# A change to a kernel

A Trainium2 kernel in raw Bass. Each change is traced through the code before it is run; then its result is given, and at the end why.

## The inputs

From the reference program:

~~~python
D_MODEL = 2048
BATCH = 1
SEQ = 512
DEPTH = 1
CHUNK = 64
CONV_DIM = D_MODEL // 2
CONV_WIDTH = 31
N_Q_HEADS = 16
N_KV_HEADS = 2
HEAD_DIM = 64
Q_DIM = N_Q_HEADS * HEAD_DIM
KV_DIM = N_KV_HEADS * HEAD_DIM
WINDOW = 128
WINDOW_CHUNKS = WINDOW // CHUNK
BAND = WINDOW_CHUNKS * CHUNK
N_BRANCHES = 2
IN_DIM = 2 * CONV_DIM + Q_DIM + 2 * KV_DIM + N_BRANCHES * D_MODEL
PEER_HEADS = 8
PEER_KEY_DIM = 256
PEER_HALF = PEER_KEY_DIM // 2
N_KEYS = 128
N_EXPERTS = N_KEYS * N_KEYS
PEER_TOPK = 16
PEER_BLOCK = 128
RMS_EPS = 1e-6
LN_EPS = 1e-5
NEG_INF = -1e30
kernel_name = "hybrid_conv_swa_sink_peer_block"
_drawn_inputs = setup_inputs
def setup_inputs(seed: int = 0) -> dict:
    key = jax.random.key(seed)
    ks = jax.random.split(key, 20)
    f32 = jnp.float32
    L = DEPTH
    def nrm(k, shape, scale):
        return jax.random.normal(k, shape, f32) * scale
    return {
        "x": jax.random.normal(ks[0], (BATCH, SEQ, D_MODEL), f32),
        "norm_mix_g": 1.0 + nrm(ks[1], (L, D_MODEL), 0.01),
        "w_in": nrm(ks[2], (L, D_MODEL, IN_DIM), D_MODEL ** -0.5),
        "conv_dw_w": nrm(ks[3], (L, CONV_WIDTH, CONV_DIM), CONV_WIDTH ** -0.5),
        "conv_dw_b": nrm(ks[4], (L, CONV_DIM), 0.01),
        "conv_ln_g": 1.0 + nrm(ks[5], (L, CONV_DIM), 0.01),
        "conv_ln_b": nrm(ks[6], (L, CONV_DIM), 0.01),
        "w_conv_out": nrm(ks[7], (L, CONV_DIM, D_MODEL), CONV_DIM ** -0.5),
        "attn_sinks": nrm(ks[8], (L, N_Q_HEADS), 0.5),
        "w_attn_out": nrm(ks[9], (L, Q_DIM, D_MODEL), Q_DIM ** -0.5),
        "w_out": nrm(ks[10], (L, D_MODEL, D_MODEL), D_MODEL ** -0.5),
        "norm_ffn_g": 1.0 + nrm(ks[11], (L, D_MODEL), 0.01),
        "peer_w_q": nrm(ks[12], (L, D_MODEL, PEER_HEADS * PEER_KEY_DIM), D_MODEL ** -0.5),
        "peer_sub_keys": nrm(ks[13], (L, PEER_HEADS, 2, N_KEYS, PEER_HALF), PEER_HALF ** -0.5),
        "peer_u": nrm(ks[14], (L, N_EXPERTS, D_MODEL), D_MODEL ** -0.5),
        "peer_v": nrm(ks[15], (L, N_EXPERTS, D_MODEL), (PEER_HEADS * PEER_TOPK) ** -0.5),
        "final_norm_g": 1.0 + nrm(ks[16], (D_MODEL,), 0.01),
    }
def setup_inputs(seed=0):
    import zlib
    import numpy as np
    out = dict(_drawn_inputs(seed))
    spreads = {}
    factors = {'norm_mix_g': 8.0,
     'conv_dw_b': 42.258,
     'conv_ln_g': 64.0,
     'conv_ln_b': 64.0,
     'attn_sinks': 8.0,
     'norm_ffn_g': 64.0,
     'final_norm_g': 33.669}
    for name, (base, spread) in spreads.items():
        noise = np.random.default_rng([zlib.crc32(name.encode()), seed]).standard_normal(out[name].shape)
        drawn = base * np.exp(spread * noise) if base else spread * noise
        out[name] = __import__('jax').numpy.asarray(drawn.astype(out[name].dtype))
    for name, factor in factors.items():
        out[name] = (out[name] * factor).astype(out[name].dtype)
    return out
~~~

## The kernel

This version passes the check below. Parts that the changes do not touch are left out, as marked.

~~~python
from contextlib import ExitStack
import numpy as np
import concourse.bass as bass
from concourse import mybir
F32 = mybir.dt.float32
F32R = mybir.dt.float32r
U32 = mybir.dt.uint32
I32 = mybir.dt.int32
ALU = mybir.AluOpType
ACT = mybir.ActivationFunctionType
AX = mybir.AxisListType
P = 128
T = 512
TB = T // P
D = 2048
KD = D // P
CONV = 1024
CC = CONV // P
TAPS = 31
PAD = TAPS - 1
NQ, NKV, HD = 16, 2, 64
QDIM = NQ * HD
# ... lines 23 to 27 left out
PH = 8
NK = 128
TOPK = 16
HK = PH * TOPK
RMS_EPS = 1e-6
LN_EPS = 1e-5
MASKED = -3.0e38
UK, UC = 8, 256
# ... lines 36 to 41 stand in the diff
U_KV = U_Q + 8
U_GLU = U_KV + 2
U_MIX = U_GLU + 16
# ... lines 45 to 53 stand in the diff
    steps = [
        ("xT", [4, 4, 4, 4, 1, 0, 0, 0], [4, 4, 4, 4, 1, 0, 0, 0]),
        ("q", [2, 2, 2, 2, 0, 0, 0, 0], [0] * 8),
# ... lines 57 to 71 left out
        FREE[name], FULL[name] = list(free), list(full)
        free = [a + b for a, b in zip(free, given_back)]
        full = [a + b for a, b in zip(full, filled)]
_count_banks()
def build(nc, x, norm_mix_g, w_in, conv_dw_w, conv_dw_b, conv_ln_g, conv_ln_b, w_conv_out, attn_sinks,
          w_attn_out, w_out, norm_ffn_g, peer_w_q, peer_sub_keys, peer_u, peer_v, final_norm_g, out):
    ctx = ExitStack()
    with ctx:
        def sb(name, shape, dt=F32, stack=ctx):
            return stack.enter_context(nc.sbuf_tensor(name, shape, dt))
        def sem(name):
            return ctx.enter_context(nc.semaphore(name))
        ident = sb("ident", [P, P])
        lnmean = sb("lnmean", [P, P])
        negdist = sb("negdist", [P, 2 * P])
        disti = sb("disti", [P, 2 * P], I32)
        vecs = sb("vecs", [P, 56 + 8 * TAPS])
        sinks = sb("sinks", [P, NQ])
        stat = sb("stat", [P, 16])
# ... lines 91 to 96 stand in the diff
        g1T, g2T = vecs[:, 0:16], vecs[:, 40:56]
        cbT, lgT, lbT = vecs[:, 16:24], vecs[:, 24:32], vecs[:, 32:40]
        cwT = vecs[:, 56:56 + 8 * TAPS].rearrange("p (t c) -> p t c", c=CC)
        xhf = XH[:, :, :].rearrange("p m n -> p (m n)")
        mixT = xhf.rearrange("p (k t) -> p k t", t=T)
# ... lines 102 to 105 left out
        uT = B[:, 0:CC * (T + PAD)].rearrange("p (c t) -> p c t", c=CC)
        OT = B[:, CC * (T + PAD):].rearrange("p (c t) -> p c t", t=T)
# ... lines 108 to 123 left out
        rstd = G[:, 4864:5376]
        sq = G[:, 5376:6400].rearrange("p (b t) -> p b t", b=2)
        vrows = G[:, 5376:5760].rearrange("p (r n) -> p r n", n=P)
# ... lines 127 to 132 stand in the diff
        sc = G[:, 3072:3584].rearrange("p (m n) -> p m n", m=TB)
        topv = G[:, 4096:5120].rearrange("p (m i k) -> p m i k", m=TB, i=2 * PH)
        topi = G[:, 5120:6144].rearrange("p (m i k) -> p m i k", m=TB, i=2 * PH)
        bestv = G[:, 3584:3648].rearrange("p (m k) -> p m k", m=TB)
        besti = G[:, 3648:3712].bitcast(U32).rearrange("p (m k) -> p m k", m=TB)
        early = ExitStack()
        aTh = sb("aTh", [P, KD, T], F32R, early)
        aTl = sb("aTl", [P, KD, T], F32R, early)
        Wh = sb("Wh", [P, 2, UK, UC], F32R, early)
        Wl = sb("Wl", [P, 2, UK, UC], F32R, early)
        raw = sb("raw", [P, 2, UK, UC], F32, early)
# ... lines 144 to 150 left out
        PS = ctx.enter_context(nc.psum_tensor("PS", [P, 8, T], F32))
        xn_ps = PS[:, 0:4, :].rearrange("p b t -> p (b t)")
        y_ps = PS[:, 4:8, :].rearrange("p b t -> p (b t)")
        w_loaded = [sem("w_loaded0"), sem("w_loaded1")]
        hi_done, lo_done = sem("hi_done"), sem("lo_done")
        halves = sem("halves")
        full = [sem(f"bank_full{b}") for b in range(8)]
        free = [sem(f"bank_free{b}") for b in range(8)]
        x_loaded = [sem(f"x_loaded{m}") for m in range(TB)]
        consts_loaded, keys_loaded, x_reloaded = (sem(n) for n in ("consts_loaded", "keys_loaded", "x_reloaded"))
        pool_const, dve_const = sem("pool_const"), sem("dve_const")
        squares_done, meansq_done, std_done, inv_done, norm_done = (
# ... lines 163 to 170 stand in the diff
        mix_ready = sem("mix_ready")
        rank_step, head_step, gate_step, sub_ready, gexp_done, idx_ready = (
            sem(n) for n in ("rank_step", "head_step", "gate_step", "sub_ready", "gexp_done", "idx_ready"))
        staged = sem("staged")
        gathered = [sem(f"gathered{s}") for s in range(RING)]
        tile_used = sem("tile_used")
# ... lines 177 to 182 left out
        def _(sp):
# ... lines 184 to 198 left out
            def load(src, k0, c0, slot):
                sp.nop(nofuse=True)
                view = src[k0 * P:(k0 + UK) * P, :].rearrange("(k p) n -> p k n", p=P)
# ... lines 202 to 209 left out
            for u in range(2):
                sp.wait_ge(lo_done, U_KV + u - 1)
                load(w_in[0], u * UK, K0, u)
            with sp.Fori(0, 4) as g:
                for u in range(4):
                    sp.wait_ge(lo_done, g * 4 + (U_GLU + u - 1))
# ... lines 216 to 247 stand in the diff
                sp.wait_ge(out_ready, m + 1)
                sp.dma_start(ot[:, bass.ds(m, 1), :], XH[:, bass.ds(m, 1), :]).then_inc(stored, 16)
            sp.wait_ge(stored, 16 * TB)
        @block.gpsimd
        def _(pool):
# ... lines 253 to 293 left out
        def _(act):
            for m in range(TB):
                act.wait_ge(x_loaded[m], 16)
                act.activation(aTl[:, 4 * m:4 * m + 4, :].rearrange("p k t -> p (k t)"), XH[:, m, :], ACT.Square,
# ... lines 298 to 306 stand in the diff
            for k in range(KD):
                act.wait_ge(full[k % 4], k // 4 + 1)
                act.activation(aTh[:, k, :], PS[:, k % 4, :], ACT.Copy, scale=g1T[:, k:k + 1]).then_inc(aT_hi, 1)
            def hi(n, slot, loads, first=False):
                act.wait_ge(w_loaded[slot], loads)
                if not first:
                    act.wait_ge(halves, n * 2 - 2)
# ... lines 314 to 320 stand in the diff
                    hi(n, n % 2, 16 * (n // 2 + 1), n < 2)
                    if u % 2:
                        act.wait_ge(halves, 2 * n)
                        for b in range(2):
                            act.activation(qT[:, it * 4 + u // 2 * 2 + b, :], PS[:, u // 2 * 2 + b, :], ACT.Copy,
                                           scale=HD ** -0.5).then_inc(free[u // 2 * 2 + b], 1)
# ... lines 327 to 374 left out
                o_copy(2)
                pt_copy(3)
                o_copy(3)
# ... lines 378 to 384 stand in the diff
                def sigmoids(first_bank, u):
                    act.wait_ge(halves, g * 12 + 2 * (n0 + u + 1))
                    for b in (first_bank, first_bank + 1):
                        act.activation(sig[:, b, :], PS[:, b, :], ACT.Sigmoid).then_inc(free[b], 1)
                mix_hi(1)
                mix_hi(2)
                if ln:
                    act.wait_ge(full[4], FULL["ln"][4] + 1)
                    act.activation(mu, PS[:, 4, :], ACT.Copy).then_inc(free[4], 1)
                    for c in range(CC):
                        act.wait_ge(centred, c + 1)
                        if c >= 2:
                            act.wait_ge(sq_used, c - 1)
                        act.activation(sq[:, c % 2, :], uT[:, c, 0:T], ACT.Square).then_inc(squared, 1)
                act.wait_ge(mix_ready, g * 4 + (4 * MIX_IT * branch + 1))
                sigmoids(0, 1)
                mix_hi(3)
# ... lines 402 to 421 stand in the diff
                for u in range(4):
                    hi4(it, U_OUT, u + 1)
# ... lines 424 to 429 stand in the diff
                               ACT.Copy).then_inc(free[b], 1)
            for m in range(TB):
                act.wait_ge(squares_done, TB + m)
# ... lines 433 to 441 stand in the diff
                        for b in range(2):
                            last_bank = 6 + b if u == 1 else 4 + b
# ... lines 444 to 452 stand in the diff
            def experts(m, last):
                act.wait_ge(y_cleared, m + 1)
                act.activation(hact[:, :], hid[:, :], ACT.Gelu_apprx_tanh).then_inc(gelu_done, 1)
                if not last:
# ... lines 457 to 467 left out
        def _(pe):
# ... lines 469 to 472 left out
            for j in range(2):
                ins = pe.transpose(PS[:, 4, 56 + j * half:56 + (j + 1) * half], vrows[0:half, 1 + j, :], ident[0:half, 0:half])
            ins.then_inc(full[4], 1)
            def to_xT(src, phase):
                for k in range(KD):
                    if FREE[phase][k % 4] + k // 4:
                        pe.wait_ge(free[k % 4], FREE[phase][k % 4] + k // 4)
                    for m in range(TB):
                        ins = pe.transpose(PS[:, k % 4, m * P:(m + 1) * P], src[:, m, k * P:(k + 1) * P], ident[:, :])
# ... lines 482 to 493 stand in the diff
                for b in range(2):
                    pe.wait_ge(free[bank + b], it + FREE[phase][bank + b])
                unit(split, 0, bank, True, False, 0)
                unit(split + 1, 1, bank, False, True, UK)
# ... lines 498 to 502 left out
            for g in range(NKV):
                pe.wait_ge(free[2 + g], FREE["kdup"][2 + g])
                for b in range(2):
                    ins = pe.matmul(PS[b * HD:(b + 1) * HD, 2 + g, :], ident[:, g * HD:(g + 1) * HD], kvT[:, 0, :],
# ... lines 507 to 512 left out
            def glu_attn(g, first):
# ... lines 514 to 563 left out
                unit(g * 4 + (U_GLU + 4), 1, 2, False, True, UK)
                for hg in (2, 3):
                    transposes(hg)
                    pv(hg)
            glu_attn(0, True)
# ... lines 569 to 578 stand in the diff
                    pe.wait_ge(free[5], FREE["ln"][5])
# ... lines 580 to 603 stand in the diff
            mix(1, 0, "mixB", True)
            with pe.Fori(1, MIX_IT) as g:
# ... lines 606 to 612 stand in the diff
                        if u % 2 == 0:
                            pe.wait_ge(free[bank], it + FREE["out"][bank])
                        for k in range(UK):
                            for j, (a, w) in enumerate(((aTh, Wh), (aTl, Wh), (aTh, Wl))):
                                ins = pe.matmul(PS[:, bank, 0:UC], a[:, (u % 2) * UK + k, m * P:(m + 1) * P],
# ... lines 618 to 625 left out
            for b in range(4, 8):
                for i in range(4):
                    ins = pe.transpose(PS[:, b, i * P:(i + 1) * P], skraw[:, 4 * (b - 4) + i, :], ident[:, :])
                ins.then_inc(full[b], 1)
            def scores(it, gg):
                for b in range(2):
                    bank = 4 + 2 * gg + b
                    pe.wait_ge(free[bank], it + FREE["pq"][bank])
                    pe.wait_ge(free[2 * gg + b], it + (FREE["pq"][2 * gg + b] + 1))
                    for m in range(TB):
                        ins = pe.matmul(PS[:, bank, m * P:(m + 1) * P], qchunk[:, b, m * P:(m + 1) * P],
                                        skT[:, bass.ds(it * 4 + (2 * gg + b), 1), :].rearrange("p a n -> p (a n)"),
                                        start=True, stop=True)
                    ins.then_inc(full[bank], 1)
# ... lines 640 to 654 stand in the diff
            scores(3, 1)
        @block.vector
        def _(v):
# ... lines 658 to 672 left out
            consts.did(v.scalar_tensor_tensor(out=negdist[:, :], in0=negdist[:, :], scalar=-1.0, in1=negdist[:, :],
                                              op0=ALU.mult, op1=ALU.min))
            consts.wait()
            consts.did(v.memset(negdist[0:CHUNK, 0:CHUNK], MASKED))
            consts.did(v.memset(negdist[0:CHUNK, 3 * CHUNK:], MASKED))
            consts.did(v.memset(negdist[CHUNK:, 0:2 * CHUNK], MASKED))
# ... lines 679 to 701 stand in the diff
                for n in range(a, b):
                    k, j = n // 2, n % 2
                    tap, c = TAPS - 1 - k, bass.ds(g * 2 + j, 1)
                    src, w = one(uT[:, c, tap:tap + T]), cwT[:, tap, c]
                    if k == 0:
                        v.wait_ge(glu_done, g * 2 + (j + 1))
                    v.wait_ge(conv_step, g * (2 * TAPS) + max(n, 1))
                    if k == 0:
                        v.tensor_scalar(acc[:, j, :], src, w, cbT[:, c], ALU.mult, ALU.add).then_inc(conv_step, 1)
                    else:
                        v.scalar_tensor_tensor(out=one(uT[:, c, 0:T]) if k == TAPS - 1 else acc[:, j, :], in0=src,
# ... lines 713 to 719 stand in the diff
            def glu_attn(g, first, base):
                lo_ = P if first else 0
                steps = Steps(attn_step, base)
                def score(hg):
                    b = hg % 2
                    s_max, s_neg, _, s_sub, _, _ = (soft[:, b, j, :] for j in range(6))
                    if not (first and hg < 2):
                        v.wait_ge(full[7], g * 4 + (FULL["attn"][7] + hg - 1))
                    for i in range(HG):
                        bank, at = 4 + i % 2, (i // 2) * 2 * P
                        if i < 2:
                            v.wait_ge(full[bank], g * 4 + (FULL["attn"][bank] + hg + 1))
                        ins = v.scalar_tensor_tensor(out=Sc[:, b, i, lo_:], in0=negdist[:, lo_:],
# ... lines 733 to 773 left out
                for b in range(2):
                    v.wait_ge(free[b], g + (FREE["glu"][b] + 1))
                    v.tensor_tensor(uT[:, bass.ds(g * 2 + b, 1), PAD:].rearrange("p a t -> p (a t)"),
                                    PS[:, 2 + b, :], glusig[:, b, :], ALU.mult).then_inc(free[2 + b], 1)
                for b in range(2):
                    v.wait_ge(free[2 + b], g + (FREE["glu"][2 + b] + 1))
                    v.sem_inc(glu_done, 1)
                return steps.n
# ... lines 782 to 793 stand in the diff
                            v.tensor_tensor(uT[:, c, 0:T], uT[:, c, 0:T], mu, ALU.subtract).then_inc(centred, 1)
                    if ln and u == 2:
                        v.wait_ge(sq_used, CC)
                        v.tensor_scalar(rstd, PS[:, 5, :], LN_EPS, None, ALU.add).then_inc(free[5], 1)
                    if ln and u == 3:
                        v.wait_ge(lnstd_done, 1)
                        steps = Steps(ln_step)
                        steps.did(v.reciprocal(rstd, rstd))
# ... lines 802 to 839 stand in the diff
                        for m in range(TB):
                            bank = 4 * (u // 2) + m
                            h = XH[:, m, bass.ds(it * 2 * UC + (u // 2) * UC, UC)]
                            v.tensor_tensor(h, PS[:, bank, 0:UC], h, ALU.add).then_inc(free[bank], 1)
            for k in range(KD):
                v.wait_ge(aT_hi, KD + 4 + k + 1)
# ... lines 846 to 851 stand in the diff
            v.reciprocal(stat[:, 12:16], stat[:, 8:12]).then_inc(inv_done, 1)
            v.wait_ge(inv_done, 2)
            def rank(it, j, blocks=range(TB), base=None):
                bank = 4 + j
                i = it * 4 + j
                b0, b1 = blocks[0], blocks[-1] + 1
                steps = Steps(rank_step, it * (4 * RANK_STEPS) + RANK_STEPS * j if base is None else base)
                v.wait_ge(full[bank], it + (FULL["pq"][bank] + 1))
                v.nop(nofuse=True)
                def src(m):
                    return PS[:, bank, m * NK:(m + 1) * NK]
                for m in blocks:
                    steps.did(v.max(bestv[:, m, 0:8], src(m)))
                steps.wait()
                for m in blocks:
                    steps.did(v.max_index(besti[:, m, 0:8], bestv[:, m, 0:8], src(m)))
                for m in blocks:
                    steps.did(v.match_replace(sc[:, m, :], bestv[:, m, 0:8], src(m), MASKED))
                steps.wait()
                v.sem_inc(free[bank], 1)
                for m in blocks:
                    steps.did(v.max(bestv[:, m, 8:16], sc[:, m, :]))
                steps.wait()
                for m in blocks:
                    steps.did(v.max_index(besti[:, m, 8:16], bestv[:, m, 8:16], sc[:, m, :]))
                steps.wait()
                steps.did(v.tensor_tensor(topv[:, b0:b1, bass.ds(i, 1), :].rearrange("p m a k -> p m (a k)"), bestv[:, b0:b1, :],
                                          stat[:, 12 + b0:12 + b1].unsqueeze(2).to_broadcast([P, b1 - b0, TOPK]), ALU.mult))
                steps.did(v.tensor_copy(topi[:, b0:b1, bass.ds(i, 1), :].rearrange("p m a k -> p m (a k)"), besti[:, b0:b1, :]))
                steps.wait()
                return steps.base + steps.n
            def choose(m, h):
                steps = Steps(head_step, m * (PH * HEAD_STEPS) + h * HEAD_STEPS)
                one, two = bass.ds(m, 1), bass.ds(h * 2, 2)
                tv, ti = (t[:, one, two, :].rearrange("p a s k -> p (a s) k") for t in (topv, topi))
                steps.did(v.tensor_tensor(cand, tv[:, 0, :].unsqueeze(2).to_broadcast([P, TOPK, TOPK]),
                                          tv[:, 1, :].unsqueeze(1).to_broadcast([P, TOPK, TOPK]), ALU.add))
                steps.wait()
                sums = cand.rearrange("p a b -> p (a b)")
                steps.did(v.max(sumv[:, 0:8], sums))
                steps.wait()
                steps.did(v.max_index(sumi[:, 0:8], sumv[:, 0:8], sums))
                steps.did(v.match_replace(cand2, sumv[:, 0:8], sums, MASKED))
                steps.wait()
                steps.did(v.max(sumv[:, 8:16], cand2))
                steps.wait()
                steps.did(v.max_index(sumi[:, 8:16], sumv[:, 8:16], cand2))
                steps.did(v.tensor_copy(tops[:, bass.ds(h, 1), :].rearrange("p a k -> p (a k)"), sumv))
                steps.wait()
                steps.did(v.tensor_scalar(sump[:, 0, :], sumi, 4, None, ALU.logical_shift_right))
                steps.did(v.tensor_scalar(sump[:, 1, :], sumi, TOPK - 1, None, ALU.bitwise_and))
                steps.wait()
                steps.did(v.tensor_copy(sumf, sump))
                steps.wait()
                steps.did(v.tensor_tensor(pick, sumf.unsqueeze(3).to_broadcast([P, 2, TOPK, TOPK]),
                                          iota16[:, :].unsqueeze(1).unsqueeze(1).to_broadcast([P, 2, TOPK, TOPK]), ALU.is_equal))
                steps.wait()
                steps.did(v.tensor_tensor(pick, pick, ti.unsqueeze(2).to_broadcast([P, 2, TOPK, TOPK]), ALU.mult))
                steps.wait()
                steps.did(v.tensor_reduce(isel, pick, AX.X, ALU.add))
                steps.wait()
                steps.did(v.scalar_tensor_tensor(out=idx[:, one, bass.ds(h * TOPK, TOPK)].rearrange("p a k -> p (a k)"),
                                                 in0=isel[:, 0, :], scalar=float(NK), in1=isel[:, 1, :],
                                                 op0=ALU.mult, op1=ALU.add))
                steps.wait()
                v.sem_inc(idx_ready, 1)
                assert steps.n == HEAD_STEPS
# ... lines 919 to 924 left out
            def gate_norm(m):
# ... lines 926 to 931 left out
                steps.did(v.tensor_tensor(gates[:, :].rearrange("p (h k) -> p h k", h=PH), tops,
                                          rs[:, 1, :].unsqueeze(2).to_broadcast([P, PH, TOPK]), ALU.mult))
# ... lines 934 to 941 stand in the diff
                        if u == 1:
                            rank(it - 1, 2)
# ... lines 944 to 963 stand in the diff
                 .then_inc(xn_in_psum, 1)
            def add_v(m, r, tiles):
                for n in range(tiles):
                    s = n % RING
                    v.wait_ge(gathered[s], m * (32 * (HK // RING)) + r * (2 * tiles) + 16 * (HK // RING + 1 + n // RING))
# ... lines 969 to 971 left out
            def experts(m, last):
# ... lines 973 to 998 left out
                v.tensor_tensor(hm, y_ps, hm, ALU.add).then_inc(y_added, 1)
                v.wait_ge(fin_sq, m + 1)
                mean_square(stat[:, 0:1], stat[:, 1:2]).then_inc(fin_ms, 1)
                v.wait_ge(fin_std, m + 1)
                v.reciprocal(stat[:, 3:4], stat[:, 2:3]).then_inc(fin_step, 1)
# ... lines 1004 to 1013 stand in the diff
    return nc
_INS = ["x", "norm_mix_g", "w_in", "conv_dw_w", "conv_dw_b", "conv_ln_g", "conv_ln_b", "w_conv_out", "attn_sinks",
        "w_attn_out", "w_out", "norm_ffn_g", "peer_w_q", "peer_sub_keys", "peer_u", "peer_v", "final_norm_g"]
def kernel(**inputs):
# ... lines 1018 to 1025 left out
    shape = arrays["in_x"].shape
# ... lines 1027 to 1030 left out
~~~

## The check

Each version is built for the chip and then run in the instruction-level simulator with its race detector on. The run must end, and the outputs must be finite and agree with the reference within bounds. A version can fail by a data race, a semaphore race, a deadlock, NaN or inf, wrong values, a read of memory that it has not written, or a refusal by the build. The simulator fills memory that was never written with NaN and refuses most reads of bytes that still belong to an earlier tile. The race detector takes semaphore waits and drains, with what follows from them, as order. Queue order serves between TensorE's matmuls and transposes, except in the row-tile case below; on another engine it does not order a compute instruction's write after an earlier compute instruction's read, whatever the distance. It also counts as data races, when nothing orders them, two engines on one PSUM bank and 32-partition quadrant, reads included; two matmuls from different row tiles of one tiling mode into one bank and quadrant; and two Pool instructions in which different Q7 cores both read or both write the same 16 partitions, the cores being counted from each operand's start partition. A wait on an engine's compute instruction covers its earlier compute instructions. Most reads of SBUF or PSUM bytes last written under another tensor's name are refused, padding included.

## Change 1, to the kernel above

~~~diff
--- before.py
+++ after.py
@@ -36,6 +36,7 @@
 RING = 8
 RANK_STEPS = 5 * TB + 2
 HEAD_STEPS = 14
+CONV_AT = (0, 12, 24, 36, 46, 54, 2 * TAPS)
 HG = 4
 SLOPES = [float(np.float32(np.power(np.float32(2.0), np.float32(-8.0 * (h + 1) / NQ)))) for h in range(NQ)]
 U_Q = 0
@@ -45,9 +46,6 @@
 MIX_IT = D // (2 * UC)
 U_OUT = U_MIX + 2 * 6 * MIX_IT
 U_PQ = U_OUT + 16
-S_MIX = U_MIX
-S_OUT = S_MIX + 2 * 4 * MIX_IT
-S_PQ = S_OUT + 16
 FREE, FULL = {}, {}
 def _count_banks():
     free, full = [0] * 8, [0] * 8
@@ -91,6 +89,11 @@
         soft = sb("soft", [P, 2, 6, HG])
         iota16i = sb("iota16i", [P, TOPK], I32)
         iota16 = sb("iota16", [P, TOPK])
+        parts = ExitStack()
+        XHr = sb("XHr", [P, TB, D], F32R, parts)
+        Br = sb("Br", [P, CC * (T + PAD) + QDIM // P * T], F32R, parts)
+        Gr = sb("Gr", [P, 6400], F32R, parts)
+        parts.close()
         XH = sb("XH", [P, TB, D])
         B = sb("B", [P, CC * (T + PAD) + QDIM // P * T])
         G = sb("G", [P, 6400])
@@ -127,6 +130,11 @@
         kvT = G[:, 4352:5376].rearrange("p (b t) -> p b t", b=2)
         sig = G[:, 0:2048].rearrange("p (b t) -> p b t", t=T)
         glusig = sq
+        OT_hi = [(0, Gr[:, 2048:3072].rearrange("p (c t) -> p c t", t=T)),
+                 (2, Gr[:, 4352:6400].rearrange("p (c t) -> p c t", t=T)),
+                 (6, XHr[:, TB - 1, D - 2 * T:].rearrange("p (c t) -> p c t", t=T))]
+        OT_lo = uT_hi = Br[:, CC * (T + PAD):].rearrange("p (c t) -> p c t", t=T)
+        uT_lo = Br[:, 0:CC * (T + PAD)].rearrange("p (c t) -> p c t", c=CC)
         skT = G[:, 0:2048].rearrange("p (i n) -> p i n", n=NK)
         skraw = G[:, 2048:4096].rearrange("p (i d) -> p i d", d=P)
         qchunk = G[:, 2048:3072].rearrange("p (b t) -> p b t", b=2)
@@ -163,8 +171,9 @@
             sem(n) for n in ("squares_done", "meansq_done", "std_done", "inv_done", "norm_done"))
         aT_hi, aT_lo = sem("aT_hi"), sem("aT_lo")
         glu_done, conv_step = sem("glu_done"), sem("conv_step")
-        centred, squared, sq_used, var_ready, lnstd_done, ln_step, u_ready = (
-            sem(n) for n in ("centred", "squared", "sq_used", "var_ready", "lnstd_done", "ln_step", "u_ready"))
+        centred, squared, sq_used, var_ready, lnstd_done, ln_step = (
+            sem(n) for n in ("centred", "squared", "sq_used", "var_ready", "lnstd_done", "ln_step"))
+        silu_done, out_hi, out_lo = sem("silu_done"), sem("out_hi"), sem("out_lo")
         blk_staged = sem("blk_staged")
         attn_step, negmax_ready, exp_done, p_ready = (
             sem(n) for n in ("attn_step", "negmax_ready", "exp_done", "p_ready"))
@@ -216,32 +225,27 @@
                     load(w_in[0], (u % 2) * UK, g * UC + (CONV if u < 2 else 0), u % 2)
             for branch, gate0, w_branch in ((0, G0 + D, w_attn_out), (1, G0, w_conv_out)):
                 with sp.Fori(0, MIX_IT) as g:
-                    n0, s0 = U_MIX + 6 * MIX_IT * branch, S_MIX + 4 * MIX_IT * branch
+                    n0 = U_MIX + 6 * MIX_IT * branch
                     for u in range(6):
-                        if u < 2:
-                            sp.wait_ge(halves, g * 12 + 2 * (n0 + u - 1))
-                        else:
-                            sp.wait_ge(lo_done, g * 4 + (s0 + u - 1))
+                        sp.wait_ge(lo_done, g * 6 + (n0 + u - 1))
                         if u < 4:
                             load(w_in[0], (u % 2) * UK, g * 2 * UC + (gate0 + u // 2 * UC), u % 2)
                         else:
                             load(w_branch[0], 0, g * 2 * UC + (u % 2) * UC, u % 2)
-            def out_units(it, first):
+            def out_units(it):
                 for u in range(4):
-                    if first and u < 2:
-                        sp.wait_ge(halves, 2 * (U_OUT + u - 1))
-                    else:
-                        sp.wait_ge(lo_done, it * 4 + (S_OUT + u - 1))
+                    sp.wait_ge(lo_done, it * 4 + (U_OUT + u - 1))
                     load(w_out[0], (u % 2) * UK, it * 2 * UC + (u // 2) * UC, u % 2)
-            out_units(0, True)
+            out_units(0)
+            sp.wait_ge(halves, 2 * U_OUT)
             sp.dma_start(g2b, norm_ffn_g[0:1, :].to_broadcast([P, D])).then_inc(keys_loaded, 16)
             sp.dma_start(gfin, final_norm_g.rearrange("(a n) -> a n", a=1).to_broadcast([P, D])).then_inc(keys_loaded, 16)
             with sp.Fori(1, 4) as it:
-                out_units(it, False)
+                out_units(it)
             sp.dma_start(skraw, peer_sub_keys[0].rearrange("h s n d -> n (h s) d")).then_inc(keys_loaded, 16)
             with sp.Fori(0, 4) as it:
                 for u in range(4):
-                    sp.wait_ge(lo_done, it * 4 + (S_PQ + u - 1))
+                    sp.wait_ge(lo_done, it * 4 + (U_PQ + u - 1))
                     load(peer_w_q[0], (u % 2) * UK, it * 2 * UC + (u // 2) * UC, u % 2)
             ot = out[0].rearrange("(m p) n -> p m n", p=P)
             with sp.Fori(0, TB) as m:
@@ -298,9 +302,10 @@
                                accum_out=stat[:, m:m + 1]).then_inc(squares_done, 1)
             act.wait_ge(meansq_done, 1)
             act.activation(stat[:, 8:12], stat[:, 4:8], ACT.Sqrt).then_inc(std_done, 1)
+            act.wait_ge(w_loaded[0], 16)
+            act.activation(Wh[:, 0, :, :], raw[:, 0, :, :], ACT.Copy).then_inc(hi_done, 1)
             act.wait_ge(inv_done, 1)
-            for m in (2, 3):
-                act.activation(XH[:, m, :], XH[:, m, :], ACT.Copy, scale=stat[:, 12 + m:13 + m]).then_inc(norm_done, 1)
+            act.activation(XH[:, 3, :], XH[:, 3, :], ACT.Copy, scale=stat[:, 15:16]).then_inc(norm_done, 1)
             act.wait_ge(full[4], 1)
             act.activation(vecs[:, :], PS[:, 4, 0:56 + 8 * TAPS], ACT.Copy).then_inc(free[4], 1)
             act.wait_ge(free[4], 1)
@@ -314,7 +319,6 @@
                 act.activation(Wh[:, slot, :, :], raw[:, slot, :, :], ACT.Copy).then_inc(hi_done, 1)
             def hi4(it, base, u):
                 hi(it * 4 + (base + u), u % 2, it * 32 + 16 * ((base + u) // 2 + 1))
-            hi(0, 0, 16, True)
             for it in range(2):
                 for u in range(4):
                     n = it * 4 + u + 1
@@ -378,7 +382,13 @@
             glu_attn(0, True)
             with act.Fori(1, 4) as g:
                 glu_attn(g, False)
-            def mix(branch, g, ln):
+            act.wait_ge(glu_done, CC)
+            act.wait_ge(free[6], FREE["mixA"][6])
+            for k0, view in OT_hi:
+                act.activation(view, OT[:, k0:k0 + view.shape[1], :], ACT.Copy).then_inc(out_hi, 1)
+            def mix_to_aT(k):
+                act.activation(aTh[:, 4 * k:4 * k + 4, :], mixT[:, 4 * k:4 * k + 4, :], ACT.Copy).then_inc(aT_hi, 1)
+            def mix(branch, g, ln, last):
                 n0 = U_MIX + 6 * MIX_IT * branch
                 def mix_hi(u):
                     hi(g * 6 + (n0 + u), u % 2, g * 48 + 16 * ((n0 + u) // 2 + 1))
@@ -402,20 +412,30 @@
                 if ln:
                     act.wait_ge(free[5], FREE["ln"][5] + 1)
                     act.activation(rstd, rstd, ACT.Sqrt).then_inc(lnstd_done, 1)
+                mix_hi(4)
+                if ln:
                     for c in range(CC):
                         act.wait_ge(ln_step, 2 + c)
                         act.activation(uT[:, c, 0:T], uT[:, c, 0:T], ACT.Silu, bias=lbT[:, c:c + 1],
-                                       scale=lgT[:, c:c + 1]).then_inc(u_ready, 1)
+                                       scale=lgT[:, c:c + 1]).then_inc(silu_done, 1)
+                    for c in range(CC):
+                        act.wait_ge(silu_done, c + 1)
+                        act.activation(uT_hi[:, c, :], uT[:, c, 0:T], ACT.Copy).then_inc(out_hi, 1)
                 sigmoids(2, 3)
+                mix_hi(5)
+                if last:
+                    act.wait_ge(mix_ready, 8 * MIX_IT - 3)
+                    for k in range(3):
+                        mix_to_aT(k)
                 mix_hi(6)
             with act.Fori(0, MIX_IT) as g:
-                mix(0, g, False)
-            mix(1, 0, True)
-            with act.Fori(1, MIX_IT) as g:
-                mix(1, g, False)
+                mix(0, g, False, False)
+            mix(1, 0, True, False)
+            with act.Fori(1, MIX_IT - 1) as g:
+                mix(1, g, False, False)
+            mix(1, MIX_IT - 1, False, True)
             act.wait_ge(mix_ready, 8 * MIX_IT + 1)
-            for k in range(4):
-                act.activation(aTh[:, 4 * k:4 * k + 4, :], mixT[:, 4 * k:4 * k + 4, :], ACT.Copy).then_inc(aT_hi, 1)
+            mix_to_aT(3)
             act.wait_ge(aT_lo, 4)
             act.dma_start(XH[:, :, :], x[0].rearrange("(m p) n -> p m n", p=P)).then_inc(x_reloaded, 16)
             with act.Fori(0, 4) as it:
@@ -424,6 +444,7 @@
             for k in range(KD):
                 act.wait_ge(full[k % 4], FULL["xnT"][k % 4] + k // 4 + 1)
                 act.activation(aTh[:, k, :], PS[:, k % 4, :], ACT.Copy, scale=g2T[:, k:k + 1]).then_inc(aT_hi, 1)
+            hi4(0, U_PQ, 1)
             for b in range(4, 8):
                 act.wait_ge(full[b], FULL["keys"][b] + 1)
                 act.activation(skT[:, 4 * b - 16:4 * b - 12, :], PS[:, b, :].rearrange("p (i n) -> p i n", i=4),
@@ -433,9 +454,9 @@
                 act.activation(squares, XH[:, m, :], ACT.Square, accum_out=stat[:, m:m + 1]).then_inc(squares_done, 1)
             act.wait_ge(meansq_done, 2)
             act.activation(stat[:, 8:12], stat[:, 4:8], ACT.Sqrt).then_inc(std_done, 1)
-            def peer_q(it, last):
+            def peer_q(it, first, last):
                 for u in range(4):
-                    if not (last and u == 3):
+                    if not (first and u == 0 or last and u == 3):
                         hi4(it, U_PQ, u + 1)
                     if u % 2:
                         act.wait_ge(halves, it * 8 + 2 * (U_PQ + u + 1))
@@ -444,9 +465,10 @@
                             act.wait_ge(full[last_bank], it + (FULL["pq"][last_bank] + u // 2))
                             act.activation(qchunk[:, b, :], PS[:, u // 2 * 2 + b, :], ACT.Copy)\
                                .then_inc(free[u // 2 * 2 + b], 1)
-            with act.Fori(0, 3) as it:
-                peer_q(it, False)
-            peer_q(3, True)
+            peer_q(0, True, False)
+            with act.Fori(1, 3) as it:
+                peer_q(it, False, False)
+            peer_q(3, False, True)
             def gate_exp(m):
                 act.wait_ge(sub_ready, m + 1)
                 act.activation(tops, tops, ACT.Exp).then_inc(gexp_done, 1)
@@ -482,12 +504,13 @@
                     ins.then_inc(full[k % 4], 1)
             pe.wait_ge(norm_done, TB)
             to_xT(XH, "xT")
-            def unit(split, slot, bank, start, stop, k0):
-                pe.wait_ge(lo_done, split)
+            def unit(n, slot, bank, start, stop, k0, acts=None):
+                pe.wait_ge(lo_done, n)
+                hi, lo = acts or ([a[:, k0 + k, :] for k in range(UK)] for a in (aTh, aTl))
                 for b in range(2):
                     for k in range(UK):
-                        for j, (w, a) in enumerate(((Wh, aTh), (Wl, aTh), (Wh, aTl))):
-                            ins = pe.matmul(PS[:, bank + b, :], w[:, slot, k, b * P:(b + 1) * P], a[:, k0 + k, :],
+                        for j, (w, a) in enumerate(((Wh, hi[k]), (Wl, hi[k]), (Wh, lo[k]))):
+                            ins = pe.matmul(PS[:, bank + b, :], w[:, slot, k, b * P:(b + 1) * P], a,
                                             start=start and k == 0 and j == 0, stop=stop and k == UK - 1 and j == 2)
                     ins.then_inc(halves, 1)
             def group(split, bank, it, phase):
@@ -569,10 +592,10 @@
             with pe.Fori(1, 4) as g:
                 glu_attn(g, False)
             def mix(branch, g, phase, ln):
-                s0 = S_MIX + 4 * MIX_IT * branch
+                s0 = U_MIX + 6 * MIX_IT * branch
                 for b in range(2):
                     pe.wait_ge(free[b], g + FREE[phase][b])
-                unit(g * 4 + (s0 + 1), 0, 0, True, False, 0)
+                unit(g * 6 + (s0 + 1), 0, 0, True, False, 0)
                 if ln:
                     pe.wait_ge(conv_step, 1 + CC * TAPS)
                     pe.wait_ge(free[4], FREE["ln"][4])
@@ -580,24 +603,25 @@
                     for c in range(CC):
                         ins = pe.matmul(PS[:, 4, :], lnmean[:, :], uT[:, c, 0:T], start=c == 0, stop=c == CC - 1)
                     ins.then_inc(full[4], 1)
-                unit(g * 4 + (s0 + 2), 1, 0, False, True, UK)
+                unit(g * 6 + (s0 + 2), 1, 0, False, True, UK)
                 if ln:
                     for c in range(CC):
                         pe.wait_ge(squared, c + 1)
                         pe.matmul(PS[:, 5, :], lnmean[:, :], sq[:, c % 2, :], start=c == 0, stop=c == CC - 1)\
                           .then_inc(sq_used, 1)
-                group(g * 4 + (s0 + 3), 2, g, phase)
-                if ln:
-                    pe.wait_ge(u_ready, CC)
+                group(g * 6 + (s0 + 3), 2, g, phase)
+                if branch:
+                    hi, lo = ([a[:, k, 0:T] for k in range(CC)] for a in (uT_hi, uT_lo))
+                    pe.wait_ge(out_lo, len(OT_hi) + CC)
+                else:
+                    hi = [view[:, k, :] for _, view in OT_hi for k in range(view.shape[1])]
+                    lo = [OT_lo[:, k, :] for k in range(CC)]
+                    pe.wait_ge(out_lo, len(OT_hi))
                 for slot in range(2):
-                    pe.wait_ge(w_loaded[slot], g * 48 + 16 * ((U_MIX + 6 * MIX_IT * branch) // 2 + 3))
-                    for b in range(2):
-                        bank = 4 + 2 * slot + b
-                        pe.wait_ge(free[bank], g + FREE[phase][bank])
-                        for k in range(UK):
-                            ins = pe.matmul(PS[:, bank, :], raw[:, slot, k, b * P:(b + 1) * P],
-                                            uT[:, k, 0:T] if branch else OT[:, k, :], start=k == 0, stop=k == UK - 1)
-                        ins.then_inc(halves, 1)
+                    bank = 4 + 2 * slot
+                    for b in (bank, bank + 1):
+                        pe.wait_ge(free[b], g + FREE[phase][b])
+                    unit(g * 6 + (s0 + 5 + slot), slot, bank, True, True, 0, (hi, lo))
             pe.wait_ge(free[6], FREE["mixA"][6])
             with pe.Fori(0, MIX_IT) as g:
                 mix(0, g, "mixA", False)
@@ -606,7 +630,7 @@
                 mix(1, g, "mixB", False)
             with pe.Fori(0, 4) as it:
                 for u in range(4):
-                    pe.wait_ge(lo_done, it * 4 + (S_OUT + u + 1))
+                    pe.wait_ge(lo_done, it * 4 + (U_OUT + u + 1))
                     pe.wait_ge(aT_lo, 2 + 2 * (u % 2))
                     for m in range(TB):
                         bank = 4 * (u // 2) + m
@@ -640,15 +664,15 @@
             def peer_q(it, first):
                 for b in (0, 1):
                     pe.wait_ge(free[b], it + FREE["pq"][b])
-                unit(it * 4 + (S_PQ + 1), 0, 0, True, False, 0)
+                unit(it * 4 + (U_PQ + 1), 0, 0, True, False, 0)
                 if not first:
                     scores(it - 1, 1)
-                unit(it * 4 + (S_PQ + 2), 1, 0, False, True, UK)
+                unit(it * 4 + (U_PQ + 2), 1, 0, False, True, UK)
                 for b in (2, 3):
                     pe.wait_ge(free[b], it + FREE["pq"][b])
-                unit(it * 4 + (S_PQ + 3), 0, 2, True, False, 0)
+                unit(it * 4 + (U_PQ + 3), 0, 2, True, False, 0)
                 scores(it, 0)
-                unit(it * 4 + (S_PQ + 4), 1, 2, False, True, UK)
+                unit(it * 4 + (U_PQ + 4), 1, 2, False, True, UK)
             peer_q(0, True)
             with pe.Fori(1, 4) as it:
                 peer_q(it, False)
@@ -679,23 +703,24 @@
             v.sem_inc(mix_ready, 1)
             def mean_square(squares, out_):
                 return v.tensor_scalar(out_, squares, 1.0 / D, RMS_EPS, ALU.mult, ALU.add)
+            def lo(n, slot):
+                v.wait_ge(hi_done, n)
+                v.tensor_tensor(Wl[:, slot, :, :], raw[:, slot, :, :], Wh[:, slot, :, :].bitcast(F32), ALU.subtract)\
+                 .then_inc(lo_done, 1)
             v.wait_ge(squares_done, TB)
             mean_square(stat[:, 0:4], stat[:, 4:8]).then_inc(meansq_done, 1)
             v.wait_ge(std_done, 1)
             v.reciprocal(stat[:, 12:16], stat[:, 8:12]).then_inc(inv_done, 1)
             v.wait_ge(inv_done, 1)
-            for m in (0, 1):
+            for m in range(3):
                 v.tensor_scalar(XH[:, m, :], XH[:, m, :], stat[:, 12 + m:13 + m], None, ALU.mult).then_inc(norm_done, 1)
+            lo(1, 0)
             v.wait_ge(free[4], 1)
             for k in range(KD):
                 v.wait_ge(aT_hi, k + 1)
                 v.scalar_tensor_tensor(out=aTl[:, k, :], in0=PS[:, k % 4, :], scalar=g1T[:, k:k + 1],
                                        in1=aTh[:, k, :].bitcast(F32), op0=ALU.mult, op1=ALU.subtract)\
                  .then_inc(free[k % 4], 1)
-            def lo(split, slot):
-                v.wait_ge(hi_done, split)
-                v.tensor_tensor(Wl[:, slot, :, :], raw[:, slot, :, :], Wh[:, slot, :, :].bitcast(F32), ALU.subtract)\
-                 .then_inc(lo_done, 1)
             def conv(g, a, b):
                 def one(ap):
                     return ap.rearrange("p a t -> p (a t)")
@@ -713,7 +738,6 @@
                                                scalar=w, in1=acc[:, j, :], op0=ALU.mult, op1=ALU.add)\
                          .then_inc(conv_step, 1)
             v.memset(uT[:, :, 0:PAD], 0.0).then_inc(conv_step, 1)
-            lo(1, 0)
             for n in range(U_GLU):
                 lo(n + 2, (n + 1) % 2)
             v.wait_ge(consts_loaded, 16 * 8)
@@ -782,12 +806,35 @@
             per_block = glu_attn(0, True, 0)
             with v.Fori(1, TB) as g:
                 glu_attn(g, False, g * per_block)
-            def mix(branch, g, phase, ln):
-                n0, s0 = U_MIX + 6 * MIX_IT * branch, S_MIX + 4 * MIX_IT * branch
-                for u in (1, 2, 3):
-                    lo(g * 4 + (s0 + u + 1), u % 2)
+            for n, (k0, view) in enumerate(OT_hi):
+                chunks = slice(k0, k0 + view.shape[1])
+                v.wait_ge(out_hi, n + 1)
+                v.tensor_tensor(OT_lo[:, chunks, :], OT[:, chunks, :], view.bitcast(F32), ALU.subtract)\
+                 .then_inc(out_lo, 1)
+            def mix_to_aT(k):
+                v.wait_ge(aT_hi, KD + k + 1)
+                v.tensor_tensor(aTl[:, 4 * k:4 * k + 4, :], mixT[:, 4 * k:4 * k + 4, :],
+                                aTh[:, 4 * k:4 * k + 4, :].bitcast(F32), ALU.subtract).then_inc(aT_lo, 1)
+            def mix(branch, g, phase, ln, last):
+                n0 = U_MIX + 6 * MIX_IT * branch
+                def products(j0):
+                    v.wait_ge(halves, g * 12 + 2 * (n0 + 5 + j0 // 2))
+                    for j in (j0, j0 + 1):
+                        v.wait_ge(free[j], g + (FREE[phase][j] + 1))
+                        v.tensor_tensor(sig[:, j, :], PS[:, 4 + j, :], sig[:, j, :], ALU.mult).then_inc(free[4 + j], 1)
+                    for j in (j0, j0 + 1):
+                        v.wait_ge(free[4 + j], g + (FREE[phase][4 + j] + 1))
+                        chunk = mixT[:, bass.ds(g * 4 + j, 1), :].rearrange("p a t -> p (a t)")
+                        if branch == 0:
+                            v.tensor_copy(chunk, sig[:, j, :]).then_inc(mix_ready, 1)
+                        else:
+                            v.tensor_tensor(chunk, chunk, sig[:, j, :], ALU.add).then_inc(mix_ready, 1)
+                for u in range(1, 7):
+                    if u == 6:
+                        products(0)
+                    lo(g * 6 + (n0 + u + 1), u % 2)
                     if branch == 0:
-                        conv(g, 12 * (u - 1), 12 * u)
+                        conv(g, CONV_AT[u - 1], CONV_AT[u])
                     if ln and u == 1:
                         v.wait_ge(free[4], FREE["ln"][4] + 1)
                         for c in range(CC):
@@ -802,38 +849,25 @@
                         steps.wait()
                         for c in range(CC):
                             steps.did(v.tensor_tensor(uT[:, c, 0:T], uT[:, c, 0:T], rstd, ALU.mult))
-                for j in range(4):
-                    bank = 4 + j
-                    if j % 2 == 0:
-                        if branch == 0 and j == 0:
-                            conv(g, 36, 50)
-                        v.wait_ge(halves, g * 12 + 2 * (n0 + 5 + j // 2))
-                    v.wait_ge(free[j], g + (FREE[phase][j] + 1))
-                    v.tensor_tensor(sig[:, j, :], PS[:, bank, :], sig[:, j, :], ALU.mult).then_inc(free[bank], 1)
-                    if j % 2:
-                        for b in (j - 1, j):
-                            v.wait_ge(free[4 + b], g + (FREE[phase][4 + b] + 1))
-                            chunk = mixT[:, bass.ds(g * 4 + b, 1), :].rearrange("p a t -> p (a t)")
-                            if branch == 0:
-                                v.tensor_copy(chunk, sig[:, b, :]).then_inc(mix_ready, 1)
-                            else:
-                                v.tensor_tensor(chunk, chunk, sig[:, b, :], ALU.add).then_inc(mix_ready, 1)
-                    if j == 1:
-                        if branch == 0:
-                            conv(g, 50, 2 * TAPS)
-                        lo(g * 4 + (s0 + 5), 0)
+                    if ln and u == 4:
+                        for c in range(CC):
+                            v.wait_ge(out_hi, len(OT_hi) + c + 1)
+                            v.tensor_tensor(uT_lo[:, c, 0:T], uT[:, c, 0:T], uT_hi[:, c, :].bitcast(F32),
+                                            ALU.subtract).then_inc(out_lo, 1)
+                    if last and u == 5:
+                        for k in range(3):
+                            mix_to_aT(k)
+                products(2)
             with v.Fori(0, MIX_IT) as g:
-                mix(0, g, "mixA", False)
-            mix(1, 0, "mixB", True)
-            with v.Fori(1, MIX_IT) as g:
-                mix(1, g, "mixB", False)
-            for k in range(4):
-                v.wait_ge(aT_hi, KD + k + 1)
-                v.tensor_tensor(aTl[:, 4 * k:4 * k + 4, :], mixT[:, 4 * k:4 * k + 4, :],
-                                aTh[:, 4 * k:4 * k + 4, :].bitcast(F32), ALU.subtract).then_inc(aT_lo, 1)
+                mix(0, g, "mixA", False, False)
+            mix(1, 0, "mixB", True, False)
+            with v.Fori(1, MIX_IT - 1) as g:
+                mix(1, g, "mixB", False, False)
+            mix(1, MIX_IT - 1, "mixB", False, True)
+            mix_to_aT(3)
             with v.Fori(0, 4) as it:
                 for u in range(4):
-                    lo(it * 4 + (S_OUT + u + 2), (u + 1) % 2)
+                    lo(it * 4 + (U_OUT + u + 2), (u + 1) % 2)
                     if u % 2:
                         v.wait_ge(x_reloaded, 16)
                         v.wait_ge(halves, it * 8 + 2 * (U_OUT + u + 1))
@@ -846,6 +880,7 @@
                 v.scalar_tensor_tensor(out=aTl[:, k, :], in0=PS[:, k % 4, :], scalar=g2T[:, k:k + 1],
                                        in1=aTh[:, k, :].bitcast(F32), op0=ALU.mult, op1=ALU.subtract)\
                  .then_inc(free[k % 4], 1)
+            lo(U_PQ + 2, 1)
             v.wait_ge(squares_done, 2 * TB)
             mean_square(stat[:, 0:4], stat[:, 4:8]).then_inc(meansq_done, 1)
             v.wait_ge(std_done, 2)
@@ -934,8 +969,8 @@
                 steps.wait()
             def peer_q(it, first, last):
                 for u in range(4):
-                    if not (last and u == 3):
-                        lo(it * 4 + (S_PQ + u + 2), (u + 1) % 2)
+                    if not (first and u == 0 or last and u == 3):
+                        lo(it * 4 + (U_PQ + u + 2), (u + 1) % 2)
                     if not first:
                         if u == 0:
                             choose(0, it * 2 - 2)
@@ -944,20 +979,19 @@
                             rank(it - 1, 3)
                         if u == 2:
                             choose(0, it * 2 - 1)
-                    if u == 3:
+                    if u == 3 and not last:
                         rank(it, 0)
                         rank(it, 1)
             peer_q(0, True, False)
             with v.Fori(1, 3) as it:
                 peer_q(it, False, False)
             peer_q(3, False, True)
-            choose(0, PH - 2)
-            ranked = RANK_STEPS * (4 * 4 - 2)
-            for blocks in (range(1), range(1, TB)):
-                for j in (2, 3):
-                    ranked = rank(3, j, blocks, ranked)
-                if blocks[0] == 0:
-                    choose(0, PH - 1)
+            ranked = RANK_STEPS * 4 * 3
+            for h in (0, 1):
+                for j in (2 * h, 2 * h + 1):
+                    ranked = rank(3, j, range(1), ranked)
+                choose(0, PH - 2 + h)
+            v.sem_inc(tile_used, RING)
             def xn_to_psum(m):
                 v.scalar_tensor_tensor(out=xn_ps, in0=XH[:, bass.ds(m, 1), :].rearrange("p a n -> p (a n)"),
                                        scalar=stat[:, bass.ds(m + 12, 1)], in1=g2b, op0=ALU.mult, op1=ALU.mult)\
@@ -1004,10 +1038,11 @@
                 v.wait_ge(fin_step, m + 1)
                 v.scalar_tensor_tensor(out=hm, in0=hm, scalar=stat[:, 3:4], in1=gfin, op0=ALU.mult,
                                        op1=ALU.mult).then_inc(out_ready, 1)
-            v.sem_inc(tile_used, RING)
             v.wait_ge(keys_loaded, 16 * 3)
+            xn_to_psum(0)
             gate_shift(0)
-            xn_to_psum(0)
+            for j in range(4):
+                ranked = rank(3, j, range(1, TB), ranked)
             with v.Fori(0, TB - 1) as m:
                 experts(m, False)
             experts(TB - 1, True)
~~~

### Trace

1. Hunks in order.
   - `CONV_AT` is added and the `S_*` counts go.
   - `XHr`, `Br`, `Gr` (F32R) are opened and closed before `XH`, `B`, `G`, with views `OT_hi`, `OT_lo`/`uT_hi`, `uT_lo`.
   - `u_ready` is replaced by `silu_done`, `out_hi`, `out_lo`.
   - SP: every load waits on `lo_done` in unit numbers, and `halves >= 2*U_OUT` precedes `g2b`.
   - ACT: the first `hi` moves up, it normalises only m=3, OT and uT are split, `mix_hi(4)`/`(5)` are added, chunk copies to `aTh` start early, and `hi4(0, U_PQ, 1)` moves up.
   - PE: `unit` takes `acts`, and branch products become split units.
   - DVE: `lo` for all six units, `products`, `last`, the rank/choose tail reordered, `tile_used` moved up.

2. Aliasing. `parts.close()` frees three tensors of the same sizes as `XH`, `B`, `G`, opened next in the same order, so each pair shares addresses. Does any read use the wrong name?
   - `OT` is read as B; `OT_lo` is written in place as Br per chunk group (0-1, 2-5, 6-7), only after `out_hi` for that group. ACT's next copy reads other chunks.
   - `uT[:, c, 0:T]` is read as B by both ACT and DVE before `uT_lo` for the same c is written.
   - PE reads `OT_lo`, `uT_lo`, `uT_hi` as Br, and `OT_hi` as Gr/XHr.
   - `mixT` chunks 14 and 15 (XHr bytes) are rewritten under XH by `tensor_copy` at g=3 before the add of branch 1 reads them.

   Names agree.

3. Are the `OT_hi` targets dead when ACT writes them? ACT waits `glu_done >= 8`. DVE raises it by 2 per g over 4 blocks, after its `glusig` reads. ACT also waits `free[6] >= FREE["mixA"][6]`, the count PE waits for before `mix(0, ...)`. Gr columns 4352:6400 hold `kvT` and `sq`. PE's reads of `kvT` precede the last `pv`, which the final `o_copy` follows. The view list puts chunks 0-1, 2-5, 6-7 in order, matching `OT_lo` k=0..7. The place of `acc` is in the omitted lines; the printed ranges leave 3072:4352 free, and nothing printed contradicts that.

4. Are the XHr bytes overwritten while PE still reads chunks 6-7? The final branch 0 trip (g=3) writes `mixT` 12, 13 in `products(0)` and 14, 15 in `products(2)`. The latter waits `halves >= 36 + 2*(26+6) = 100`, both product units of that trip complete. The bytes are free by then.

5. Unit numbers: U_KV=8, U_GLU=10, U_MIX=26, branch 1 at 50, U_OUT=74, U_PQ=90. SP at g=0, u=2 waits `lo_done >= 27`, so unit 26, the previous user of slot 0, has been read by ACT and DVE. At g=3, branch 1, u=5 it waits 18+50+4=72, so unit 71 is done. `out_units(0)` u=0 waits 73. `mix_hi(6)` at g=3 expects 144+16*29=608=16*38 loads, equal to unit 74's 74//2+1. DVE's last mix `lo` is 18+50+7=75 and the next is 76. Counts are continuous. `Wl` reuse is ordered because `hi` waits for the halves of unit n-2 and `lo` waits `hi_done`.

6. Could ACT, PE and DVE block each other in `mix`? Take n0=26, g=0. ACT does hi 27, 28; sigmoids on 56 halves; hi 29; hi 30 on 58 halves; sigmoids 2,3 on 60; hi 31 on 60; hi 32 on 62. DVE does `lo` 28..32, then `products(0)` on 62 halves (unit 30, needing lo 31), then `lo` 33 (needing ACT's hi 32), then `products(2)` on 64. PE unit 30 needs lo 31 and `out_lo >= 3`, both earlier. Each wait has an earlier producer.

7. Same question for `mix(1, 0, ..., True)`. ACT: sqrt, then hi 54, silu, copies. DVE u=3 runs lo 54 (hi 53 precedes the sqrt), the reciprocal and eight multiplies, with `ln_step` 2+c feeding silu. DVE u=4 takes lo 55 from `mix_hi(4)`, then `out_hi` 4..11, raising `out_lo` to 11, which PE awaits as 3+8. `silu_done >= c+1` orders ACT's own read after write. `uT_hi` covers `OT_lo`, whose last PE reads end before 100 halves; ACT's earlier branch 1 waits exceed that. Closed.

8. Early `mix_to_aT` in the last trip writes `aTh` chunks 0-11. Are units 68-71 still reading it? ACT has waited in `sigmoids(2, 3)` for 36+2*54=144 halves, the end of unit 71, and units 72, 73 read only uT views. `mix_ready` starts at 1, gains 16 and 12, giving 29 = 8*4-3, so `mixT` 0-11 are final. DVE follows through `aT_hi` 17..19, and chunk group 3 through `mix_ready` 33 on ACT and `aT_hi` 20 on DVE. PE's `aT_lo` waits of 2 and 4 still fit. The x reload waits `aT_lo >= 4`.

9. `g2b` load: the old waits at u=1 gave `halves >= 2*U_OUT`; the added line restores exactly that before the DMA.

10. Conv slices: 0,12,24,36,46,54,62 cover 62 steps per g; `conv_step` ends at 1+248, PE's 1+CC*TAPS. Norm: DVE gives 3, ACT 1, PE waits 4. The first `hi` needs only `w_loaded[0]`; its `lo(1, 0)` runs after three normalisations and depends on nothing from PE.

11. PQ: `hi4(0, U_PQ, 1)` is unit 91, waiting halves 180, the end of the out units; DVE's `lo(92, 1)` matches. Both skip u=0 in the first `peer_q`. ACT issues the hi before its squares and DVE the lo before its mean, so no cycle forms.

12. Rank tail: 12 full ranks of 22 steps give 264 = RANK_STEPS*12. One-block ranks add 7 each, three-block ones 17, chained through `ranked`. `choose(0, 6)` reads topv 12,13 from ranks j=0,1; `choose(0, 7)` reads 14,15. Removed `rank(3,0)`/`(3,1)` in `peer_q` feed nobody before: `scores(3,0)` needs the frees of `rank(2,0..1)`, and `scores(3,1)` those of `rank(2,2..3)`, run at u=1. `free[4]`, `free[5]` gain one extra each, after PE's last printed wait on them.

13. Does the earlier `tile_used` release ring tiles too soon, if they overlay `early`? By then DVE has waited `full[7]` for `scores(3,1)`, the last PE instruction; all units, ACT hi and DVE lo passes precede it. `choose` ends with `steps.wait()`. The later ranks touch PSUM 4-7, G scratch and `stat` only. The pool's wait is not printed.

14. `xn_to_psum(0)` writes banks 0-3 before the remaining ranks read banks 4-7. ACT's `qchunk` reads of banks 0-3 precede the scores, ordered through `full[6]`, `full[7]`. `y_ps` is used only in `experts`, after the ranks. `tops` is untouched by `rank`, so ACT's exp after `gate_shift(0)` has no rival.

15. Operands: split products are F32R written by ACT Copy or DVE subtract, as `aTh`/`aTl` are; `bitcast(F32)` serves DVE reads. Moving width is 512, one PSUM bank, the limit the Trainium skill gives under PSUM. Three split terms keep the accuracy of the other units. Accumulation starts at k=0, j=0 for each bank.

16. No fault emerges. The riskiest access is the XHr part of `OT_hi` inside `mixT`, closed by `products(2)`'s `halves` wait. Omitted buffer places leave some doubt. The forecast is a pass.

Verdict before the run: it passes the check (chance of passing: 79 in 100).

### Result

The version passed the check.

## Why change 1 passed

A near version failed with a data race:

~~~text
RaceCondition: Single-core race (core 0)
READ(B) without proper synchronization with prior op WRITE(B) which is Activation instruction #199, but this READ is only synchronized with Activation instructions through #198.
Prior Instruction I-1110 : ACT Activation out=[dt.float32@B_set:R[Activation_tmp_1108][[8432, 128], [512, 2], [1, 128]]] in=[dt.float32@PS_set+3072:[[4096, 128], [1, 256]], 0, 1, 0] func=ActivationFunctionType.Copy  update:S[bank_free6]++1
Current Instruction I-1116 : ACT Activation out=[dt.float32r@XHr_set+7168:[[8192, 128], [1, 1024]]] in=[dt.float32@B_set+7408:[[8432, 128], [1, 1024]], 0, 1, 0] func=ActivationFunctionType.Copy  update:S[out_hi]++1
~~~

From that version to this one:

~~~diff
--- before.py
+++ after.py
@@ -384,4 +384,5 @@
                 glu_attn(g, False)
             act.wait_ge(glu_done, CC)
+            act.wait_ge(free[6], FREE["mixA"][6])
             for k0, view in OT_hi:
                 act.activation(view, OT[:, k0:k0 + view.shape[1], :], ACT.Copy).then_inc(out_hi, 1)
~~~

The riskiest new access is ACT's reread of `OT`. `o_copy(3)` has just written it on the same engine, and `act.activation(view, OT[:, k0:k0 + view.shape[1], :], ACT.Copy)` then splits it. Earlier, the printed consumer of `OT` in branch 0 was PE, protected by `pe.wait_ge(free[6], FREE["mixA"][6])`; that wait does nothing for ACT.

In the near version I-1110 copies PSUM bank 6 (offset 3072 = 6*512) into B and increments `bank_free6`. I-1116 reads B from 7408 = 4336 + 6*512, chunks 6 and 7, into `XHr+7168`, the last `OT_hi` view. The message says the read is ordered only through ACT #198, while the write is #199. `act.wait_ge(glu_done, CC)` therefore did not cover that last copy.

The added `act.wait_ge(free[6], FREE["mixA"][6])` is a count reached only with I-1110's own increment, so the write is complete before the reads.

The deciding rule is the checker's: on ACT, program order does not make an earlier write visible to a later read. The message shows it applied. The VectorE page of the Trainium skill agrees in kind, reporting a stale same-engine read after write, but also that one intervening DVE op removed it. Whether this spaced ACT pair would fail on a chip was not run.

The trace in hindsight. The forecast was right, but only half of the decisive wait was explained. Step 3 quoted `free[6] >= FREE["mixA"][6]` and the final `o_copy`, yet used them to show that the `OT_hi` targets were dead. No step asked whether ACT's own writes of `OT`, the source, had finished; step 16's riskiest access was the XHr part of `OT_hi` inside `mixT`. Recounted unit numbers, halves, load counts and rank steps agree with the code. Steps 3 and 13 rested partly on left-out lines, the place of `acc` and the pool's wait; the pass settles both for the simulator.

To carry over. When a change makes ACT reread a buffer that ACT itself has just written and only another engine used to read, check that ACT has a wait that covers the last write, such as one on that write's own increment or on a later ACT compute instruction's, or an explicit drain; the other engine's wait alone and ACT's program order do not supply that order to the race detector.
